# A change to a kernel

A Trainium2 kernel in Tile for eight cores. Each change is traced through the code before it is run; then its result is given, and at the end why.

## The inputs

From the reference program:

~~~python
D_MODEL = 1024
BATCH = 1
SEQ = 1024
DEPTH = 2
CHUNK = 64
NORM_EPS = 1e-6
A_HEAD_DIM = 64
A_WIDTH = D_MODEL // 2
A_HEADS = A_WIDTH // A_HEAD_DIM
A_DECAY_LORA = 64
A_ICLR_LORA = 64
A_VRES_LORA = 32
A_GATE_LORA = 128
A_GN_EPS = 64e-5
B_HEAD_DIM = 128
B_WIDTH = D_MODEL // 2
B_HEADS = B_WIDTH // B_HEAD_DIM
B_CONV = 4
EVEN_IN = 3 * A_WIDTH + 4 * B_WIDTH + 2 * B_HEADS
MIX_WIDTH = A_WIDTH + B_WIDTH
C_HEAD_DIM = 64
C_HEADS = D_MODEL // C_HEAD_DIM
C_WIDTH = C_HEADS * C_HEAD_DIM
C_WINDOW_CHUNKS = 8
C_MAX_REL = 256
D_FF = 4 * D_MODEL
PLE_DIM = 256
N_EVEN = (DEPTH + 1) // 2
N_ODD = DEPTH // 2
kernel_name = 'hybrid_rwkv7_gdn_chunkattn_trunk'
~~~

The reference program's inputs, by name, type and shape, before any split over the cores:

~~~text
x: bfloat16 [1, 1024, 1024]
p: bfloat16 [2, 1, 1024, 256]
norm_mix_g: bfloat16 [2, 1024]
norm_ffn_g: bfloat16 [2, 1024]
even_w_in: bfloat16 [1, 1024, 3592]
rwkv_mu_proj: bfloat16 [1, 3, 512]
rwkv_mu_lora: bfloat16 [1, 3, 1024]
rwkv_w0: bfloat16 [1, 512]
rwkv_w1: bfloat16 [1, 1024, 64]
rwkv_w2: bfloat16 [1, 64, 512]
rwkv_a0: bfloat16 [1, 512]
rwkv_a1: bfloat16 [1, 1024, 64]
rwkv_a2: bfloat16 [1, 64, 512]
rwkv_g1: bfloat16 [1, 1024, 128]
rwkv_g2: bfloat16 [1, 128, 512]
rwkv_k_k: bfloat16 [1, 512]
rwkv_k_a: bfloat16 [1, 512]
rwkv_r_k: bfloat16 [1, 8, 64]
rwkv_ln_g: bfloat16 [1, 512]
rwkv_ln_b: bfloat16 [1, 512]
rwkv_v_mu: bfloat16 [0, 1024]
rwkv_v0: bfloat16 [0, 512]
rwkv_v1: bfloat16 [0, 1024, 32]
rwkv_v2: bfloat16 [0, 32, 512]
gdn_conv_w: bfloat16 [1, 4, 1536]
gdn_a_log: bfloat16 [1, 4]
gdn_dt_bias: bfloat16 [1, 4]
gdn_norm_g: bfloat16 [1, 128]
even_w_out: bfloat16 [1, 1024, 1024]
attn_w_qkv: bfloat16 [1, 1024, 3072]
attn_q_g: bfloat16 [1, 64]
attn_k_g: bfloat16 [1, 64]
attn_rel_bias: bfloat16 [1, 16, 513]
attn_w_out: bfloat16 [1, 1024, 1024]
mlp_w1: bfloat16 [2, 1024, 4096]
mlp_w2: bfloat16 [2, 4096, 1024]
ple_w_proj: bfloat16 [2, 256, 1024]
ple_norm_g: bfloat16 [2, 1024]
ple_w_gate: bfloat16 [2, 1024, 1024]
~~~

## The kernel

This version passes the check below. Parts that the changes do not touch are left out, as marked.

~~~python
import math
import numpy as np
import concourse.bass as bass
from concourse import mybir
AF = mybir.ActivationFunctionType
ALU = mybir.AluOpType
AX = mybir.AxisListType
BF = mybir.dt.bfloat16
FH = mybir.dt.float16
F32 = mybir.dt.float32
FR = mybir.dt.float32r
ALL = [list(range(8))]
# ... lines 13 to 29 left out
    same = (t[:, None] // 64) == (t[None, :] // 64)
# ... lines 31 to 48 left out
class Emit:
    def __init__(self, tc, ins, outs):
        self.tc, self.nc, self.ins, self.outs = tc, tc.nc, ins, outs
# ... lines 52 to 60 left out
    def pst(self, shape=(128, 512), dt=F32):
        if self.psx is not None:
            self.flip ^= 1
            if self.flip:
                return self.psx.tile(list(shape), dt, name="ps", tag="psx")
        return self.psp.tile(list(shape), dt, name="ps", tag="ps")
    def piece(self, key, pool, gate=None):
        nc, ins = self.nc, self.ins
        nm, i, q = key
        t = pool.tile([128, 8, 1024], BF, name="wst", tag="wst")
        if gate is not None:
            nc.gpsimd.tensor_copy(t[0:1, 0, 0:1], gate)
        if nm == "wo0":
            for h in range(2):
                nc.sync.dma_start(out=t[h * 64:h * 64 + 64], in_=ins["even_w_out"][0, h * 512:h * 512 + 512, :].rearrange("(r p) n -> p r n", p=64))
            return t
        if nm == "w1":
            src = ins["mlp_w1"][i].rearrange("(k p) n -> p k n", p=128)[:, :, q * 1024:(q + 1) * 1024]
        elif nm == "w2":
            src = ins["mlp_w2"][i, q * 1024:(q + 1) * 1024, :].rearrange("(k p) n -> p k n", p=128)
        elif nm == "wg":
            src = ins["ple_w_gate"][i].rearrange("(k p) n -> p k n", p=128)
        else:
            src = ins["attn_w_out"][0].rearrange("(k p) n -> p k n", p=128)
        nc.sync.dma_start(out=t[:], in_=src)
        return t
# ... lines 87 to 97 left out
        ps = self.pst((128, 1024), FH)
# ... lines 99 to 103 left out
    def setup(self):
        nc, ins, cp = self.nc, self.ins, self.cp
# ... lines 106 to 109 left out
        ch = cp.tile([128, h.shape[1]], FH, name="ch")
# ... lines 111 to 116 left out
        self.id16 = ch[:, 0:128]
# ... lines 118 to 120 left out
        self.blk16 = ch[:, o:o + 128]
# ... lines 122 to 135 left out
    def bcast_row(self, pool, src, n, nm, eng=None):
# ... lines 137 to 139 left out
    def load_a(self, pa):
        nc, ins, pid = self.nc, self.ins, self.pid
        B, C1 = self.B, self.C1
# ... lines 143 to 146 left out
        wA = self.wA = pa.tile([128, 8, 322], BF, name="wA")
# ... lines 148 to 150 left out
        ld = nc.sync.dma_start
# ... lines 152 to 188 left out
        ld(out=wa2[0:64, 0:64], in_=ins["rwkv_w2"][0])
        ld(out=wa2[64:128, 64:128], in_=ins["rwkv_a2"][0])
        g2 = self.g2 = B.tile([128, 64], BF, name="g2")
        ld(out=g2[:], in_=ins["rwkv_g2"][0])
        wa0 = self.wa0 = B.tile([1, 4, 128], BF, name="wa0")
        for i, nm in enumerate(("rwkv_w0", "rwkv_a0")):
            ld(out=wa0[:, :, i * 64:i * 64 + 64], in_=ins[nm][0:1, :].unsqueeze(1).to_broadcast([1, 4, 64]))
        self.kaB = self.bcast_row(B, ins["rwkv_k_a"][0:1, :], 64, "kaB", nc.sync)
        self.rkB = self.bcast_row(B, ins["rwkv_r_k"][0], 64, "rkB", nc.sync)
        self.lngB = self.bcast_row(B, ins["rwkv_ln_g"][0:1, :], 64, "lngB", nc.sync)
# ... lines 199 to 204 stand in the diff
        for k in range(8):
            if eng == "v":
# ... lines 207 to 213 stand in the diff
        z = [pa.tile([128, 1027], FH, name=f"z{i}") for i in range(3)]
        z3 = pa.tile([128, 1025], FH, name="z3")
# ... lines 216 to 221 left out
        Bb = self.Bb = K.tile([128, 8, 2, 64], FH, name="Bb")
        Kb = self.Kb = K.tile([128, 8, 2, 64], FH, name="Kb")
        self.Kd = K.tile([128, 8, 2, 128], FH, name="Kd")
# ... lines 225 to 235 left out
        def scale(c):
# ... lines 237 to 297 left out
        def mix(j, h):
            zt, d = ((z3, self.rk), (z4, self.vg))[j]
            ps = self.pst()
            for i in range(4):
                t0 = (h * 4 + i) * 128
# ... lines 303 to 308 stand in the diff
                for k in range(8):
                    nc.tensor.matmul(pl[:, i * 128:(i + 1) * 128], w[:, k, i * 128:(i + 1) * 128], ho[:, k, o:o + 128], start=(o == 2 and k == 0), stop=(o == 1 and k == 7))
# ... lines 311 to 313 left out
        A.activation(tg[:], pl[:, 128:256], AF.Tanh, scale=0.5)
        V.tensor_copy(hm[64:128, 0:128], pl[64:128, 0:128])
        V.tensor_scalar(hm[:, 128:256], tg[:], 0.5, 0.5, op0=ALU.mult, op1=ALU.add)
        hid = self.hid = B.tile([128, 8, 256], FH, name="hid")
        with tc.collective(replica_groups=ALL, shared_outs=[hid[:]], sems=1) as cc:
            (recv,) = cc.sems
            inc = cc.remote_dma_broadcast_einops(hid[:], hm[:], remote_sem=recv, repeat="R p f -> S p R f")
# ... lines 321 to 345 left out
        def sumsq(i, hf):
            sq = pa.tile([128, 512], BF, name="gsq", tag="gsq", bufs=2)
            V.tensor_tensor(sq[:], s[i][:, hf * 512:hf * 512 + 512], s[i][:, hf * 512:hf * 512 + 512], op=ALU.mult)
            def mm():
                ps = self.pst()
                nc.tensor.matmul(ps[:], self.ones_bf[:], sq[:], start=True, stop=True)
                ln = self.lns[1 - i]
                A.activation(ln[:, hf, :], ps[:], AF.Ln, scale=0.25, bias=self.bias[:, 0:1])
            return mm
        r, k, v = self.rk[:, :, 0:64], self.rk[:, :, 64:128], self.vg[:, :, 0:64]
        self.V = v
# ... lines 357 to 385 stand in the diff
        ev[1]()
        conv(1, 1)
# ... lines 388 to 395 left out
                nc.tensor.matmul(psw[h][:, i * 128:(i + 1) * 128], hid[:, h * 4 + i, 0:128], self.wa2[:], start=False, stop=(i == 3), skip_group_check=True)
        psg = self.pst()
# ... lines 398 to 407 stand in the diff
        ev[0]()
        sgf = sg[:].rearrange("p c j -> p (c j)")
        pe = []
        for lhs in self.cr:
# ... lines 412 to 422 stand in the diff
        ps = self.pst()
        for c in range(8):
            nc.tensor.matmul(ps[:, c * 2:c * 2 + 2], z[2][0:66, 3 + c * 128:131 + c * 128], self.id16[0:66, 64:66], start=True, stop=True)
        psd = self.pst()
        for c in range(8):
            nc.tensor.matmul(psd[0:64, c * 2:c * 2 + 2], sg[:, c, :], self.co2r[:], start=True, stop=True)
# ... lines 429 to 432 left out
        V.tensor_scalar(y[:], ba[:, :, 1], al32[:, 1:2], None, op0=ALU.add)
        ny = C.tile([128, 8], F32, name="gny")
        V.scalar_tensor_tensor(ny[:], y[:], -1.0, y[:], op0=ALU.mult, op1=ALU.min)
        A.activation(eG[:], v3(pe[0][:]), AF.Exp)
        be = self.be = K.tile([128, 8], F32, name="be")
        A.activation(be[:], ba[:, :, 0], AF.Tanh, scale=0.5)
        A.activation(ny[:], ny[:], AF.Exp)
        ea = C.tile([128, 1], F32, name="gea")
        A.activation(ea[:], al32[:, 0:1], AF.Exp)
# ... lines 442 to 459 stand in the diff
        R16 = self.R16 = K.tile([64, 8, 128], FH, name="R16")
        A4 = K.tile([128, 8, 4, 128], FH, name="A4")
        self.ATr, self.Arb, Aak, self.Ark = [A4[:, :, i, :] for i in range(4)]
        BTs, pps = {}, {}
        def inner_t(c):
# ... lines 465 to 471 stand in the diff
                A.activation(BTs[c][:], ps[0:64, :], AF.Copy)
        def inner_m(c):
            BT = BTs[c]
            G.tensor_copy(R16[:, c, :], BT[:, 384:512].bitcast(F32))
            pm = self.pst()
            nc.tensor.matmul(pm[:, 0:256], BT[:, 0:128], BT[:, 256:512], start=True, stop=True)
            nc.tensor.matmul(pm[:, 256:512], BT[:, 128:256], BT[:, 256:512], start=True, stop=True)
# ... lines 479 to 492 left out
        nbe = self.nbe = K.tile([128, 8], F32, name="nbe")
# ... lines 494 to 509 left out
        def norm(i, hf):
            sl = slice(hf * 512, hf * 512 + 512)
# ... lines 512 to 521 left out
        E = self.gE = K.tile([128, 32], F32, name="gE")
# ... lines 523 to 548 left out
        for e in range(2):
            rr = slice(e * 64, e * 64 + 64)
            G.tensor_tensor(Kb[rr, :, e, :], k2[rr], eS[rr], op=ALU.mult)
        self.XR = XR = K.tile([128, 8, 128], FH, name="XR")
        G.tensor_copy(XR[:, :, 0:64], At[:].bitcast(F32))
        self.diagD = K.tile([64, 16, 64], F32, name="diagD")
        G.tensor_tensor(self.diagD[:], self.id16[0:64, 0:64].unsqueeze(1).to_broadcast([64, 16, 64]), D[:].unsqueeze(2).to_broadcast([64, 16, 64]), op=ALU.mult)
        bon = self.bon = B.tile([128, 8, 64], FH, name="bon")
        G.tensor_tensor(bon[:], r, k2[:], op=ALU.mult)
        ps = self.pst()
# ... lines 559 to 565 stand in the diff
        zs = []
        for i in range(5):
            zt = C.tile([128, 8, 128], FH, name="Z" + nm, tag="Z" + nm, bufs=2)
            zs.append(zt)
        nc.vector.tensor_tensor(TT[:], AT[:], self.m1.unsqueeze(1).to_broadcast([128, 8, 128]), op=ALU.mult)
        nc.vector.tensor_tensor(TT[:], TT[:], self.id16.unsqueeze(1).to_broadcast([128, 8, 128]), op=ALU.add)
        ps = self.pst((128, 1024), FH)
        for c in range(8):
            nc.tensor.transpose(ps[:, c * 128:(c + 1) * 128], TT[:, c, :], self.id16)
        nc.scalar.activation(T[:].rearrange("p c t -> p (c t)"), ps[:], AF.Copy)
        yield None
        for i, b in enumerate((2, 4, 8, 16, 32)):
            nb = 128 // (2 * b)
            Z = zs[i]
            v4 = lambda t, h: t[:].rearrange("p c (n two b) -> p c n two b", two=2, b=b)[:, :, :, h, :]
# ... lines 581 to 584 left out
            pv = lambda p: p[:].rearrange("p (c n b) -> p c n b", c=8, b=b)
            nc.vector.tensor_tensor(v4(Z, 0), pv(ps), self.zm[i].rearrange("p (n b) -> p n b", b=b).unsqueeze(1).to_broadcast([128, 8, nb, b]), op=ALU.mult)
            yield None
            if b < 32:
                pb = self.pst()
                for c in range(8):
                    sl = slice(c * 64, (c + 1) * 64)
                    nc.tensor.matmul(pb[:, sl], TT[:, c, :], v4(Z, 0)[:, c], start=True, stop=False)
                    nc.tensor.matmul(pb[:, sl], self.id16, v4(T, 0)[:, c], start=False, stop=True)
                nc.scalar.activation(v4(T, 0), pv(pb), AF.Copy)
# ... lines 595 to 602 stand in the diff
        nc = self.nc
        self.WU = WU = C.tile([128, 8, 128], FH, name="WU")
        for h in range(2):
            ps = self.pst()
# ... lines 607 to 613 stand in the diff
            ps = self.pst()
            for i in range(4):
                c = h * 4 + i
                nc.tensor.matmul(ps[0:64, i * 128:(i + 1) * 128], WU[:, c, 0:64], self.Bb[:, c].rearrange("p e j -> p (e j)"), start=True, stop=True)
            nc.vector.tensor_tensor(MT[:, h * 8:h * 8 + 8, :], self.diagD[:, h * 8:h * 8 + 8, :], ps[0:64, :].rearrange("p (c j) -> p c j", c=8), op=ALU.add)
            ps = self.pst()
            for i in range(4):
# ... lines 621 to 626 stand in the diff
        self.junk = C.tile([128, 64], BF, name="junkc")
        self.Ysum = C.tile([128, 8], F32, name="Ysum")
        self.Ysq = C.tile([128, 8], F32, name="Ysq")
        yield
    def rwkv_step(self, ch):
        nc = self.nc
        c, e = divmod(ch, 2)
# ... lines 634 to 646 stand in the diff
        if e == 1:
            nc.scalar.activation(self.Y[:, c, :], self.py[:], AF.Copy, accum_out=self.Ysum[:, c:c + 1])
            nc.scalar.activation(self.junk[:], self.py[:], AF.Square, accum_out=self.Ysq[:, c:c + 1])
    def post_prep(self, C):
        nc = self.nc
        B = self.B
        bc = lambda t: t[:].unsqueeze(1).to_broadcast([128, 8, 64])
        bon = self.bon
        nc.gpsimd.tensor_tensor(bon[:], bon[:], bc(self.rkB), op=ALU.mult)
        yield
        bs = B.tile([128, 8], F32, name="bs")
        nc.vector.tensor_reduce(bs[:], bon[:], axis=AX.X, op=ALU.add)
        self.G1 = G1 = B.tile([128, 8, 64], FH, name="G1")
        nc.gpsimd.tensor_tensor(G1[:], self.gg[:], bc(self.lngB), op=ALU.mult)
        yield
        self.BV = bv = B.tile([128, 8, 64], F32, name="bv")
        nc.gpsimd.tensor_tensor(bv[:], self.V, bs[:].unsqueeze(2).to_broadcast([128, 8, 64]), op=ALU.mult)
        self.SG = sg = B.tile([128, 8, 64], F32, name="sgate")
        nc.vector.scalar_tensor_tensor(sg[:], self.tgate[:], 1.0, self.gate, op0=ALU.add, op1=ALU.mult)
        ng = B.tile([128, 64], F32, name="ngh")
        nc.vector.tensor_scalar(ng[:], self.ngB[:], 0.5, None, op0=ALU.mult)
        yield
        nc.gpsimd.tensor_tensor(bv[:], bv[:], bc(self.lnbB), op=ALU.add)
        yield
        nc.gpsimd.tensor_tensor(bv[:], bv[:], self.gg[:], op=ALU.mult)
        yield
        nc.gpsimd.tensor_tensor(sg[:], sg[:], bc(ng), op=ALU.mult)
        yield
    def rwkv_out(self, C, h, dst):
        nc = self.nc
        cs = slice(h * 4, h * 4 + 4)
        sm, sq = self.Ysum[:, cs], self.Ysq[:, cs]
# ... lines 679 to 682 left out
        nc.vector.scalar_tensor_tensor(vr[:], sq, 1.0 / 64, vr[:], op0=ALU.mult, op1=ALU.subtract)
# ... lines 684 to 693 stand in the diff
        yield
    def gdn_pre(self, K, C):
        nc = self.nc
        qT, kT = self.qT, self.kT
        self.ATg = ATg = K.tile([128, 8, 128], FH, name="ATg")
        self.qkT = qkT = K.tile([128, 8, 128], FH, name="qkT")
        pk = [self.pst(), self.pst()]
        for c in range(8):
            t = slice(c * 128, (c + 1) * 128)
            nc.tensor.matmul(pk[c // 4][:, (c % 4) * 128:(c % 4) * 128 + 128], kT[:, t], kT[:, t], start=True, stop=True)
        for c in range(8):
            nc.vector.scalar_tensor_tensor(ATg[:, c, :], pk[c // 4][:, (c % 4) * 128:(c % 4) * 128 + 128], self.nbe[:, c:c + 1], self.Ds[:, c, :], op0=ALU.mult, op1=ALU.mult)
        yield
    def gdn_rows(self, K, C):
        nc = self.nc
        qT, kT, E, Kd, Dm, qkT = self.qT, self.kT, self.gE, self.Kd, self.Dm, self.qkT
        p3 = lambda p, n: p[:, 0:8 * n].rearrange("p (c j) -> p c j", c=8)
        b3 = lambda a, n: a.unsqueeze(2).to_broadcast([128, 8, n])
        self.XG = XG = K.tile([128, 8, 192], FH, name="XG")
        Kr = C.tile([128, 8, 128], FH, name="Kr")
        pk = self.pst((128, 1024), FH)
        for c in range(8):
            t = slice(c * 128, (c + 1) * 128)
# ... lines 717 to 723 stand in the diff
        yield
        pv = self.pst((128, 1024), FH)
        for c in range(8):
            nc.tensor.transpose(pv[:, c * 64:(c + 1) * 64], self.s2[:, c * 128:(c + 1) * 128], self.id16[0:64, 0:64])
        nc.scalar.activation(XG[:, :, 0:64], p3(pv, 64), AF.Copy, scale=0.5)
        yield
        pq = self.pst((128, 1024), FH)
        self.Qd = Qd = K.tile([128, 8, 128], FH, name="Qd")
# ... lines 732 to 734 left out
        for c in range(8):
            nc.scalar.activation(Qd[:, c, :], pq[:, c * 128:(c + 1) * 128], AF.Copy, scale=E[:, c:c + 1])
        yield
        nc.vector.tensor_tensor(Dm[:], Dm[:], self.le16.unsqueeze(1).to_broadcast([128, 8, 128]), op=ALU.mult)
        for h in range(2):
            p = self.pst()
            for i in range(4):
                t = slice((h * 4 + i) * 128, (h * 4 + i + 1) * 128)
# ... lines 743 to 748 stand in the diff
        for h in range(4):
            ps = self.pst()
# ... lines 751 to 793 stand in the diff
            nc.vector.tensor_tensor(self.dst_g[:, c, :], self.po[:], self.SG[:, c, :], op=ALU.mult)
            nc.scalar.activation(self.junk[:], self.po[:], AF.Square, accum_out=self.ossq[:, c:c + 1])
    def ffn(self, P, F, xr, gB, w1, w2, nm):
        nc = self.nc
        hn = P.tile([128, 1024], FH, name="hn", tag="hn")
        self.rms_rows(P, xr, gB, hn[:], "f" + nm)
# ... lines 800 to 814 left out
        pa, pb = self.pst(), self.pst()
# ... lines 816 to 821 left out
    def ple_load(self, i):
        nc, ins = self.nc, self.ins
        P = self.pp
        pt = P.tile([128, 256], BF, name="pt", tag="pt")
        nc.sync.dma_start(out=pt[:], in_=ins["p"][i, 0])
        wp = P.tile([128, 2, 1024], BF, name="wp", tag="wp")
        nc.sync.dma_start(out=wp[:], in_=ins["ple_w_proj"][i].rearrange("(k p) n -> p k n", p=128))
        pg = P.tile([128, 1024], BF, name="pg", tag="pg")
        nc.sync.dma_start(out=pg[:], in_=ins["ple_norm_g"][i:i + 1, :].to_broadcast([128, 1024]))
        return pt, wp, pg
    def ple_pre(self, i, ld):
        nc = self.nc
# ... lines 834 to 840 stand in the diff
        pT = P.tile([128, 256], FH, name="pT", tag="pT")
        nc.vector.tensor_copy(pT[:], ps[:, 0:256])
        pn = self.lp.tile([128, 1024], FH, name=f"pn{i}")
        ssq = P.tile([128, 2], F32, name="pssq", tag="pssq")
        p2 = [self.pst(), self.pst()]
        for n in range(2):
            for k in range(2):
                nc.tensor.matmul(p2[n][:], pT[:, k * 128:(k + 1) * 128], wp[:, k, n * 512:(n + 1) * 512], start=(k == 0), stop=(k == 1))
            junk = P.tile([128, 512], BF, name="junkp", tag="junkp")
            nc.scalar.activation(junk[:], p2[n][:], AF.Square, accum_out=ssq[:, n:n + 1])
        rs = P.tile([128, 1], F32, name="prs", tag="prs")
        nc.vector.tensor_tensor(rs[:], ssq[:, 0:1], ssq[:, 1:2], op=ALU.add)
        nc.vector.tensor_scalar(rs[:], rs[:], 4.0 / 1024, 4e-6, op0=ALU.mult, op1=ALU.add)
        nc.gpsimd.tensor_tensor(rs[:], rs[:], self.mhalf[:, 0:1], op=ALU.pow)
        for n in range(2):
            sl = slice(n * 512, (n + 1) * 512)
            nc.vector.scalar_tensor_tensor(pn[:, sl], p2[n][:], rs[:, 0:1], pg[:, sl], op0=ALU.mult, op1=ALU.mult)
        return pn
    def ple(self, P, xr, wg, pn):
# ... lines 860 to 864 left out
        for n in range(2):
# ... lines 866 to 869 left out
            sl = slice(n * 512, (n + 1) * 512)
# ... lines 871 to 873 left out
    def outproj(self, xr, yT, wo):
        nc = self.nc
        for n in range(2):
# ... lines 877 to 879 left out
            sl = slice(n * 512, (n + 1) * 512)
            nc.vector.tensor_tensor(xr[:, sl], xr[:, sl], ps[:], op=ALU.add)
    def attn_load(self):
        nc, ins, pid, cp, P = self.nc, self.ins, self.pid, self.lp, self.pp
        self.wa = cp.tile([128, 8, 384], BF, name="wa16")
        wsrc = ins["attn_w_qkv"][0].rearrange("(k p) n -> p k n", p=128)
        for i in range(3):
# ... lines 887 to 923 stand in the diff
        for i in range(2):
            o = P.tile([128, 1024], FH, name=f"aqk{i}")
            for hf in range(2):
# ... lines 927 to 929 left out
                sq = P.tile([128, 512], BF, name="asq", tag="asq", bufs=2)
                nc.scalar.activation(sq[:], ps[:], AF.Square)
# ... lines 932 to 943 left out
        V = P.tile([128, 8, 128], FH, name="aV")
# ... lines 945 to 950 left out
        for b in range(8):
# ... lines 952 to 954 left out
            for h in range(2):
# ... lines 956 to 967 left out
                pt = self.pst((128, 1024), FH)
# ... lines 969 to 972 left out
                po = self.pst()
# ... lines 974 to 976 left out
    def run(self):
        tc, nc, ins = self.tc, self.nc, self.ins
        from contextlib import ExitStack
        self.psx, self.flip = None, 0
        with ExitStack() as st:
            self.cp = cp = st.enter_context(tc.sbuf_pool(name="cp", bufs=1))
            self.psp = st.enter_context(tc.psum_pool(name="psp", bufs=4))
            if DEBUG:
                self.dbgp = st.enter_context(tc.sbuf_pool(name="dbgp", bufs=1))
            self.idbf = cp.tile([128, 128], BF, name="idbf")
            self.blkbf = cp.tile([128, 128], BF, name="blkbf")
            self.setup()
            with ExitStack() as sL, ExitStack() as sx:
# ... lines 990 to 1036 stand in the diff
                cc.wait_inc(recv, inc, acquire=[a2r[:]])
            with tc.sbuf_pool(name="wst2", bufs=4, reuse_waits="tile") as wB, tc.sbuf_pool(name="P", bufs=1, reuse_waits="tile") as P, tc.psum_pool(name="psa", bufs=2, reuse_waits="tile") as self.psa:
                g = a2r[0:1, 0, 0:1]
                w1_0 += [self.piece(("w1", 0, q), wB, g) for q in (2, 3)]
                w2_0 = [self.piece(("w2", 0, q), wB, g) for q in range(2)]
                s4 = P.tile([128, 4], F32, name="s4")
                s8 = P.tile([128, 8], F32, name="s8")
                nc.vector.tensor_tensor(s8[:].unsqueeze(2), a2r[:, :, 128:129], a2r[:, :, 128:129], op=ALU.mult)
                ss = s8[:].rearrange("p (h two) -> p h two", two=2)
                nc.vector.scalar_tensor_tensor(s4[:], ss[:, :, 0], 1e-6, ss[:, :, 1], op0=ALU.add, op1=ALU.add)
                nc.gpsimd.tensor_tensor(s4[:], s4[:], self.mhalf[:, 0:4], op=ALU.pow)
                yv = a2r[:, :, 64:128].rearrange("p (h two) d -> p h two d", two=2)
# ... lines 1049 to 1065 stand in the diff
                with tc.sbuf_pool(name="At", bufs=1, reuse_waits="tile") as A:
                    hn = P.tile([128, 1024], FH, name="hn", tag="hn")
                    ssq = P.tile([128, 1], F32, name="ssql1")
                    junk = P.tile([128, 1024], BF, name="junk", tag="junk")
                    nc.scalar.activation(junk[:], xr[:], AF.Square, accum_out=ssq[:])
                    nc.vector.tensor_scalar(ssq[:], ssq[:], 1.0 / 1024, 1e-6, op0=ALU.mult, op1=ALU.add)
                    nc.gpsimd.tensor_tensor(ssq[:], ssq[:], self.mhalf[:, 0:1], op=ALU.pow)
                    nc.vector.tensor_scalar(hn[:], xr[:], ssq[:, 0:1], None, op0=ALU.mult)
# ... lines 1074 to 1076 left out
                    with tc.collective(replica_groups=ALL, shared_outs=[hall[:]], sems=1) as cc:
                        (recv,) = cc.sems
                        inc = cc.remote_dma_broadcast_einops(hall[:].rearrange("p r k t -> p r (k t)"), hmine[:].rearrange("p k t -> p (k t)"), remote_sem=recv, repeat="R p f -> S p R f")
# ... lines 1080 to 1088 left out
                    with tc.collective(replica_groups=ALL, shared_outs=[orc[:]], sems=1) as cc:
                        (recv,) = cc.sems
                        inc = cc.remote_dma_broadcast_einops(orc[:], oat[:], remote_sem=recv, rearrange="R p S f -> S p R f")
# ... lines 1092 to 1097 left out
                with tc.sbuf_pool(name="F1", bufs=1, reuse_waits="tile") as F:
# ... lines 1099 to 1103 left out
                    with tc.collective(replica_groups=ALL, shared_outs=[xall[:]], sems=1) as cc:
                        (recv,) = cc.sems
                        inc = cc.remote_dma_broadcast_einops(xall[:], xo[:], remote_sem=recv, repeat="R p f -> S p R f")
# ... lines 1107 to 1110 left out
        ps = self.pst((128, 1024), FH)
# ... lines 1112 to 1116 left out
    def rwkv_steps(self, C, dst):
        out = iter(())
        for ch in range(16):
            self.rwkv_step(ch)
            yield
            next(out, None)
            if ch % 8 == 7:
                out = self.rwkv_out(C, ch // 8, dst)
                next(out)
        yield from out
    def gdn_steps(self):
        for ch in range(16):
            self.gdn_step(ch)
            yield
    @staticmethod
    def chain_of(first, *rest):
        yield from first
        for r in rest:
            yield from r()
    @staticmethod
    def drain(gens):
        last = [None] * len(gens)
        live = list(range(len(gens)))
        while live:
            for i in list(live):
                try:
                    last[i] = next(gens[i])
                except StopIteration:
                    live.remove(i)
        return last
def kernel(tc, ins, outs):
    Emit(tc, ins, outs).run()
~~~

## The check

Each version is built for the chip and then run in the instruction-level simulator with its race detector on. The run must end, and the outputs must be finite and agree with the reference within bounds. A version can fail by a data race, a semaphore race, a deadlock, NaN or inf, wrong values, a read of memory that it has not written, or a refusal by the build. The simulator fills memory that was never written with NaN and refuses most reads of bytes that still belong to an earlier tile. Tile gives a tile its slot at its first write; tiles of one tag take their slots in the order in which the code first writes them, while other ready work may be reordered; a deadlock over slots is found when the kernel is built. The race detector takes semaphore waits and drains, with what follows from them, as order. Queue order serves between TensorE's matmuls and transposes, except in the row-tile case below; on another engine it does not order a compute instruction's write after an earlier compute instruction's read, whatever the distance. It also counts as data races, when nothing orders them, two engines on one PSUM bank and 32-partition quadrant, reads included; two matmuls from different row tiles of one tiling mode into one bank and quadrant; and two Pool instructions in which different Q7 cores both read or both write the same 16 partitions, the cores being counted from each operand's start partition. A wait on an engine's compute instruction covers its earlier compute instructions. Most reads of SBUF or PSUM bytes last written under another tensor's name are refused, padding included.

## Change 1, to the kernel above

~~~diff
--- before.py
+++ after.py
@@ -199,6 +199,22 @@
         self.lnbB = self.bcast_row(B, ins["rwkv_ln_b"][0:1, :], 64, "lnbB", nc.sync)
         self.ngB = B.tile([128, 64], BF, name="ngB")
         ld(out=self.ngB[:], in_=ins["gdn_norm_g"][0:1, bass.ds((pid % 2) * 64, 64)].to_broadcast([128, 64]))
+    def rel_bias(self, P):
+        nc = self.nc
+        self.bm = [self.cp.tile([128, 640], BF, name=f"bm{h}") for h in range(2)]
+        for h in range(2):
+            rb = P.tile([1, 513], BF, name=f"rb{h}")
+            nc.sync.dma_start(out=rb[:], in_=self.ins["attn_rel_bias"][0, h:h + 1, :])
+            rv = P.tile([1, 768], BF, name=f"rv{h}")
+            nc.gpsimd.tensor_copy(rv[:, 0:383], rb[:, 512:513].to_broadcast([1, 383]))
+            nc.gpsimd.tensor_copy(rv[:, 383:768], rb[:, 128:513][:, ::-1])
+            sd = nc.dram_tensor(f"rvd{h}", [1, 768], BF)
+            nc.sync.dma_start(out=sd[:, :], in_=rv[:])
+            sk = nc.dram_tensor(f"rvs{h}", [128, 768], BF)
+            nc.sync.dma_start(out=sk[:, :], in_=sd[0:1, :].to_broadcast([128, 768]))
+            base = sk[:, :]
+            skew = bass.AP(base.tensor, 127, [[767, 128], [1, 640]])
+            nc.sync.dma_start(out=self.bm[h][:], in_=skew)
     def fold(self, w, a, b, eng="v"):
         nc = self.nc
         w16 = w[:].bitcast(FH)
@@ -207,7 +223,7 @@
                 nc.vector.tensor_scalar(w16[:, k, a:b], w[:, k, a:b], self.g0[:, k:k + 1], None, op0=ALU.mult)
             else:
                 nc.scalar.activation(w16[:, k, a:b], w[:, k, a:b], AF.Copy, scale=self.g32[:, k:k + 1])
-    def front(self, pa, K, C):
+    def front(self, pa, K, C, R):
         nc, tc, pid = self.nc, self.tc, self.pid
         B = self.B
         V, A, G = nc.vector, nc.scalar, nc.gpsimd
@@ -303,6 +319,7 @@
                 nc.tensor.matmul(ps[:, i * 128:(i + 1) * 128], zt[:, t0 + 1:t0 + 129], dm[:, 2 + j, :], start=True, stop=False)
                 nc.tensor.matmul(ps[:, i * 128:(i + 1) * 128], zt[:, t0:t0 + 128], dm[:, j, :], start=False, stop=True)
             V.tensor_copy(d[:, h * 4:h * 4 + 4, :].rearrange("p c t -> p (c t)"), ps[:])
+        self.rel_bias(pa)
         pl = self.pst()
         for i in range(2):
             for w, o in ((la, 2), (lb, 1)):
@@ -357,29 +374,29 @@
         self.gate = self.vg[:, :, 64:128]
         bc = lambda t: t[:].unsqueeze(1).to_broadcast([128, 8, 64])
         tt = lambda o, a, b, op: V.tensor_tensor(o, a, b, op=op)
-        t1 = C.tile([128, 8, 64], FH, name="t1")
+        t1 = R.tile([128, 8, 64], FH, name="t1")
         tt(t1[:], k, bc(self.kkB), ALU.mult)
-        sq = C.tile([128, 8, 64], F32, name="sq", tag="f2", bufs=2)
+        sq = R.tile([128, 8, 64], F32, name="sq", tag="f2", bufs=2)
         self.fold(self.wA, 0, 128, "a")
         A.activation(sq[:], t1[:], AF.Square)
         ev[0]()
-        rn = C.tile([128, 8], F32, name="rn")
+        rn = R.tile([128, 8], F32, name="rn")
         V.tensor_reduce(rn[:], sq[:], axis=AX.X, op=ALU.add)
         V.tensor_scalar(rn[:], rn[:], 1e-6, None, op0=ALU.add)
         G.tensor_tensor(rn[:], rn[:], self.mhalf[:, 0:8], op=ALU.pow)
         ev[1]()
         ev = [proj(w16, 0, 128, hf, z[0], 3) for hf in range(2)]
         self.fold(self.wA, 256, 322, "a")
-        kah = C.tile([128, 64], F32, name="kah")
+        kah = R.tile([128, 64], F32, name="kah")
         V.tensor_scalar(kah[:], self.kaB[:], 0.5, None, op0=ALU.mult)
-        kam = C.tile([128, 64], F32, name="kam")
+        kam = R.tile([128, 64], F32, name="kam")
         V.tensor_scalar(kam[:], self.kaB[:], -0.5, 1.0, op0=ALU.mult, op1=ALU.add)
         V.tensor_copy(self.le32r[:], self.le32)
         V.tensor_copy(self.id32r[:], self.id16)
         for d, m in zip(self.cr, (self.cle, self.clt, self.cgt)):
             V.tensor_copy(d[:], m)
         V.tensor_copy(self.co2r[:], self.co2)
-        kk = C.tile([128, 8, 64], FH, name="kk")
+        kk = R.tile([128, 8, 64], FH, name="kk")
         tt(kk[:], t1[:], rn[:].unsqueeze(2).to_broadcast([128, 8, 64]), ALU.mult)
         ev[0]()
         conv(1, 0)
@@ -398,10 +415,10 @@
         for c in range(8):
             nc.tensor.matmul(psg[:, c * 64:(c + 1) * 64], hid[:, c, 128:256], self.g2[:], start=True, stop=True)
         v3 = lambda ap: ap.rearrange("p (c j) -> p c j", c=8)
-        sgw = C.tile([128, 8, 128], F32, name="sgw")
+        sgw = R.tile([128, 8, 128], F32, name="sgw")
         for h in range(2):
             A.activation(sgw[:, h * 4:h * 4 + 4, :].rearrange("p c j -> p (c j)"), psw[h][:], AF.Tanh, scale=0.5)
-        sg = C.tile([128, 8, 64], FR, name="sg")
+        sg = R.tile([128, 8, 64], FR, name="sg")
         V.tensor_scalar(sg[:], sgw[:, :, 0:64], 0.5, 0.5, op0=ALU.mult, op1=ALU.add)
         tha = sgw[:, :, 64:128]
         ev = [proj(w16, 256, 66, 1, z[2], 3)]
@@ -412,11 +429,11 @@
             ps = self.pst()
             nc.tensor.matmul(ps[:], lhs[:], sgf, start=True, stop=True)
             pe.append(ps)
-        aa = C.tile([128, 8, 64], FH, name="aa")
+        aa = R.tile([128, 8, 64], FH, name="aa")
         V.tensor_scalar(aa[:], tha, 0.5, 0.5, op0=ALU.mult, op1=ALU.add)
-        bb = self.bb = C.tile([128, 8, 64], FH, name="bb")
+        bb = self.bb = R.tile([128, 8, 64], FH, name="bb")
         tt(bb[:], kk[:], aa[:], ALU.mult)
-        eG, eGn, eX, eS = [C.tile([128, 8, 64], F32, name=f"e{n}") for n in "GNXS"]
+        eG, eGn, eX, eS = [R.tile([128, 8, 64], F32, name=f"e{n}") for n in "GNXS"]
         A.activation(eX[:], v3(pe[1][:]), AF.Exp)
         A.activation(eGn[:], v3(pe[0][:]), AF.Exp, scale=-1.0)
         ba = B.tile([128, 8, 2], F32, name="ba")
@@ -442,18 +459,18 @@
         A.activation(eS[:], v3(pe[2][:]), AF.Exp)
         D = self.D = K.tile([64, 16], F32, name="D")
         A.activation(D[:], psd[0:64, 0:16], AF.Exp)
-        At = C.tile([128, 8, 64], FR, name="At")
+        At = R.tile([128, 8, 64], FR, name="At")
         V.scalar_tensor_tensor(At[:], kk[:], -1.0, eX[:], op0=ALU.mult, op1=ALU.mult)
-        Bt = C.tile([128, 8, 64], FR, name="Bt")
+        Bt = R.tile([128, 8, 64], FR, name="Bt")
         tt(Bt[:], bb[:], eGn[:], ALU.mult)
-        t2 = C.tile([128, 8, 64], F32, name="t2", tag="f2", bufs=2)
+        t2 = R.tile([128, 8, 64], F32, name="t2", tag="f2", bufs=2)
         tt(t2[:], tha, bc(kah), ALU.mult)
         tt(t2[:], t2[:], bc(kam), ALU.add)
-        k2 = self.k2 = C.tile([128, 8, 64], FH, name="k2")
+        k2 = self.k2 = R.tile([128, 8, 64], FH, name="k2")
         tt(k2[:], t2[:], k, ALU.mult)
-        Kt = C.tile([128, 8, 64], FR, name="Kt")
+        Kt = R.tile([128, 8, 64], FR, name="Kt")
         tt(Kt[:], k2[:], eGn[:], ALU.mult)
-        Rt = C.tile([128, 8, 64], FR, name="Rt")
+        Rt = R.tile([128, 8, 64], FR, name="Rt")
         tt(Rt[:], r, eG[:], ALU.mult)
         self.tgate = B.tile([128, 8, 64], FH, name="tgate")
         A.activation(self.tgate[:], self.gate, AF.Tanh, scale=0.5)
@@ -465,7 +482,7 @@
             pps[c] = ps = self.pst()
             for i, sx in enumerate((Bt, Kt, At, Rt)):
                 nc.tensor.matmul(ps[0:64, i * 128:(i + 1) * 128], sx[:, c, :], self.id32r[:], start=True, stop=True)
-            BTs[c] = C.tile([64, 512], FR, name="BT", tag="BT", bufs=4)
+            BTs[c] = R.tile([64, 512], FR, name="BT", tag="BT", bufs=4)
             if c % 2 and c > 2:
                 V.tensor_copy(BTs[c][:], ps[0:64, :])
             else:
@@ -559,7 +576,7 @@
         for c in range(8):
             nc.tensor.matmul(ps[:, c * 64:(c + 1) * 64], Aak[:, c], v[:, c, :], start=True, stop=True)
         A.activation(XR[:, :, 64:128], ps[:].rearrange("p (c j) -> p c j", c=8), AF.Copy)
-    def invert(self, C, AT, nm):
+    def invert(self, C, AT, nm, act):
         nc = self.nc
         TT = C.tile([128, 8, 128], FH, name="TT" + nm)
         T = C.tile([128, 8, 128], FH, name="T" + nm)
@@ -595,8 +612,14 @@
                 yield None
             pa = self.pst()
             for c in range(8):
-                nc.tensor.matmul(pa[:, c * 64:(c + 1) * 64], Z[:, c, :], v4(TT, 1)[:, c], start=True, stop=True)
-            nc.vector.tensor_tensor(v4(TT, 1), v4(TT, 1), pv(pa), op=ALU.add)
+                sl = slice(c * 64, (c + 1) * 64)
+                nc.tensor.matmul(pa[:, sl], Z[:, c, :], v4(TT, 1)[:, c], start=True, stop=not act)
+                if act:
+                    nc.tensor.matmul(pa[:, sl], self.id16, v4(TT, 1)[:, c], start=False, stop=True)
+            if act:
+                nc.scalar.activation(v4(TT, 1), pv(pa), AF.Copy)
+            else:
+                nc.vector.tensor_tensor(v4(TT, 1), v4(TT, 1), pv(pa), op=ALU.add)
             yield None
         yield TT
     def rwkv_mid(self, C, TT):
@@ -607,7 +630,7 @@
             for c in range(4):
                 nc.tensor.matmul(ps[:, c * 128:(c + 1) * 128], TT[:, h * 4 + c, :], self.XR[:, h * 4 + c, :], start=True, stop=True)
             nc.scalar.activation(WU[:, h * 4:h * 4 + 4, :].rearrange("p c t -> p (c t)"), ps[:], AF.Copy)
-        yield
+            yield
         self.MT = MT = C.tile([64, 16, 64], FH, name="MTr")
         self.QT = QT = C.tile([64, 8, 128], FH, name="QTr")
         for h in range(2):
@@ -621,6 +644,8 @@
                 c = h * 4 + i
                 nc.tensor.matmul(ps[0:64, i * 128:(i + 1) * 128], WU[:, c, 0:64], self.Arb[:, c, :], start=True, stop=True)
             nc.vector.tensor_tensor(QT[:, h * 4:h * 4 + 4, :], self.R16[:, h * 4:h * 4 + 4, :], ps[0:64, :].rearrange("p (c j) -> p c j", c=4), op=ALU.add)
+            if h == 0:
+                yield
         self.H = C.tile([64, 17, 64], FH, name="H")
         nc.vector.memset(self.H[:, 0, :], 0.0)
         self.Y = C.tile([128, 8, 64], F32, name="Y")
@@ -634,13 +659,13 @@
         r = slice(e * 64, e * 64 + 64)
         H = self.H
         if ch < 15:
-            ps = self.psc.tile([64, 64], F32, name="chr", tag="chr")
-            nc.tensor.matmul(ps[:], self.Bb[:, c, e, :], self.WU[:, c, 64:128], start=True, stop=False)
-            nc.tensor.matmul(ps[:], self.Kb[:, c, e, :], self.V[:, c, :], start=False, stop=False)
-            nc.tensor.matmul(ps[:], self.MT[:, ch, :], H[:, ch, :], start=False, stop=True)
-            nc.vector.tensor_copy(H[:, ch + 1, :], ps[:])
+            ps = self.pst()[0:64, 0:64]
+            nc.tensor.matmul(ps, self.Bb[:, c, e, :], self.WU[:, c, 64:128], start=True, stop=False)
+            nc.tensor.matmul(ps, self.Kb[:, c, e, :], self.V[:, c, :], start=False, stop=False)
+            nc.tensor.matmul(ps, self.MT[:, ch, :], H[:, ch, :], start=False, stop=True)
+            nc.vector.tensor_copy(H[:, ch + 1, :], ps)
         if e == 0:
-            self.py = self.psc.tile([128, 64], F32, name="py", tag="py")
+            self.py = self.psc.tile([128, 64], F32, name="py", tag="py", bufs=2)
             nc.tensor.matmul(self.py[:], self.Arb[:, c, :], self.WU[:, c, 64:128], start=True, stop=False, skip_group_check=True)
             nc.tensor.matmul(self.py[:], self.Ark[:, c, :], self.V[:, c, :], start=False, stop=False, skip_group_check=True)
         nc.tensor.matmul(self.py[r, :], self.QT[:, c, r], H[:, ch, :], start=False, stop=(e == 1), skip_group_check=True)
@@ -684,10 +709,13 @@
         nc.vector.tensor_scalar(vr[:], vr[:], 0.0, 64e-5, op0=ALU.max, op1=ALU.add)
         nc.gpsimd.tensor_tensor(vr[:], vr[:], self.mhalf[:, 0:4], op=ALU.pow)
         yield
+        yield
         nc.vector.tensor_tensor(mn[:], mn[:], vr[:], op=ALU.mult)
         for i in range(4):
             c = h * 4 + i
             nc.vector.tensor_scalar(self.Y[:, c, :], self.Y[:, c, :], vr[:, i:i + 1], mn[:, i:i + 1], op0=ALU.mult, op1=ALU.add)
+            if i % 2:
+                yield
         nc.vector.tensor_tensor(self.Y[:, cs, :], self.Y[:, cs, :], self.G1[:, cs, :], op=ALU.mult)
         yield
         nc.vector.tensor_tensor(dst[:, cs, :], self.Y[:, cs, :], self.BV[:, cs, :], op=ALU.add)
@@ -717,7 +745,9 @@
             nc.tensor.transpose(pk[:, t], kT[:, t], self.id16)
         nc.scalar.activation(Kr[:].rearrange("p c t -> p (c t)"), pk[:], AF.Copy)
         yield
-        nc.vector.tensor_tensor(XG[:, :, 64:192], p3(pk, 128), b3(E[:, 0:8], 128), op=ALU.mult)
+        nE = C.tile([128, 8], F32, name="nE")
+        nc.vector.tensor_scalar(nE[:], E[:, 0:8], -1.0, None, op0=ALU.mult)
+        nc.vector.tensor_tensor(XG[:, :, 64:192], p3(pk, 128), b3(nE[:], 128), op=ALU.mult)
         for e in range(2):
             rr = slice(e * 64, e * 64 + 64)
             nc.gpsimd.tensor_tensor(Kd[rr, :, e, :], Kr[rr], b3(E[:, 8:16], 128)[rr], op=ALU.mult)
@@ -743,6 +773,10 @@
                 nc.tensor.matmul(p[:, i * 128:(i + 1) * 128], kT[:, t], qT[:, t], start=True, stop=True)
             nc.vector.tensor_tensor(qkT[:, h * 4:h * 4 + 4, :].rearrange("p c t -> p (c t)"), p[:], Dm[:, h * 4:h * 4 + 4, :].rearrange("p c t -> p (c t)"), op=ALU.mult)
             yield
+        self.dG = dG = K.tile([128, 16, 128], FH, name="dG")
+        for e in range(2):
+            nc.gpsimd.tensor_tensor(dG[:].rearrange("p (c e) t -> p c e t", e=2)[:, :, e, :], self.id16.unsqueeze(1).to_broadcast([128, 8, 128]), b3(E[:, 16 + e * 8:24 + e * 8], 128), op=ALU.mult)
+            yield
     def gdn_mid(self, C, TT):
         nc = self.nc
         self.UW = UW = C.tile([128, 8, 192], FH, name="UW")
@@ -751,43 +785,50 @@
             for i in range(2):
                 c = h * 2 + i
                 nc.tensor.matmul(ps[:, i * 192:(i + 1) * 192], TT[:, c, :], self.XG[:, c, :], start=True, stop=True)
-            for i in range(2):
-                c = h * 2 + i
-                nc.scalar.activation(UW[:, c, 0:64], ps[:, i * 192:i * 192 + 64], AF.Copy, scale=self.be[:, c:c + 1])
-                nc.scalar.activation(UW[:, c, 64:192], ps[:, i * 192 + 64:(i + 1) * 192], AF.Copy, scale=self.nbe[:, c:c + 1])
-        yield
+            if h % 2:
+                for i in range(2):
+                    c = h * 2 + i
+                    nc.scalar.activation(UW[:, c, :], ps[:, i * 192:(i + 1) * 192], AF.Copy, scale=self.be[:, c:c + 1])
+                yield
+            else:
+                nc.vector.tensor_tensor(UW[:, h * 2:h * 2 + 2, :], ps[:, 0:384].rearrange("p (c j) -> p c j", c=2), self.be[:, h * 2:h * 2 + 2].unsqueeze(2).to_broadcast([128, 2, 192]), op=ALU.mult)
         self.MTg = MT = C.tile([128, 16, 128], FH, name="MTg")
         self.QTg = QT = C.tile([128, 8, 128], FH, name="QTg")
+        self.S = C.tile([128, 17, 64], FH, name="S")
+        nc.gpsimd.memset(self.S[:, 0, :], 0.0)
         for h in range(4):
             ps = self.pst()
-            for i in range(2):
-                c = h * 2 + i
-                nc.tensor.matmul(ps[:, i * 256:(i + 1) * 256], UW[:, c, 64:192], self.Kd[:, c].rearrange("p e j -> p (e j)"), start=True, stop=True)
             for i in range(4):
                 c, e = divmod(h * 4 + i, 2)
-                nc.vector.scalar_tensor_tensor(MT[:, h * 4 + i, :], self.id16, self.gE[:, 16 + e * 8 + c:17 + e * 8 + c], ps[:, i * 128:(i + 1) * 128], op0=ALU.mult, op1=ALU.add)
-        for h in range(2):
-            ps = self.pst()
-            for i in range(4):
-                c = h * 4 + i
-                nc.tensor.matmul(ps[:, i * 128:(i + 1) * 128], self.Qd[:, c, :], self.id16, start=True, stop=False)
-                nc.tensor.matmul(ps[:, i * 128:(i + 1) * 128], UW[:, c, 64:192], self.qkT[:, c, :], start=False, stop=True)
-            nc.scalar.activation(QT[:, h * 4:h * 4 + 4, :].rearrange("p c t -> p (c t)"), ps[:], AF.Copy)
-        self.S = C.tile([128, 17, 64], FH, name="S")
-        nc.vector.memset(self.S[:, 0, :], 0.0)
-        yield
+                nc.tensor.matmul(ps[:, i * 128:(i + 1) * 128], UW[:, c, 64:192], self.Kd[:, c, e, :], start=True, stop=False)
+                nc.tensor.matmul(ps[:, i * 128:(i + 1) * 128], self.id16, self.dG[:, h * 4 + i, :], start=False, stop=True)
+            o = MT[:, h * 4:h * 4 + 4, :].rearrange("p c t -> p (c t)")
+            if h % 2:
+                nc.vector.tensor_copy(o, ps[:])
+                yield
+            else:
+                nc.scalar.activation(o, ps[:], AF.Copy)
+            if h % 2 == 0:
+                q = h // 2
+                ps = self.pst()
+                for i in range(4):
+                    c = q * 4 + i
+                    nc.tensor.matmul(ps[:, i * 128:(i + 1) * 128], self.Qd[:, c, :], self.id16, start=True, stop=False)
+                    nc.tensor.matmul(ps[:, i * 128:(i + 1) * 128], UW[:, c, 64:192], self.qkT[:, c, :], start=False, stop=True)
+                nc.scalar.activation(QT[:, q * 4:q * 4 + 4, :].rearrange("p c t -> p (c t)"), ps[:], AF.Copy)
+                yield
     def gdn_step(self, ch):
         nc = self.nc
         c, e = divmod(ch, 2)
         r = slice(e * 64, e * 64 + 64)
         S, UW = self.S, self.UW
         if ch < 15:
-            ps = self.psc.tile([128, 64], F32, name="chg", tag="chg")
-            nc.tensor.matmul(ps[:], self.Kd[:, c, e, :], UW[:, c, 0:64], start=True, stop=False)
-            nc.tensor.matmul(ps[:], self.MTg[:, ch, :], S[:, ch, :], start=False, stop=True)
-            nc.vector.tensor_copy(S[:, ch + 1, :], ps[:])
+            ps = self.pst()[:, 0:64]
+            nc.tensor.matmul(ps, self.Kd[:, c, e, :], UW[:, c, 0:64], start=True, stop=False)
+            nc.tensor.matmul(ps, self.MTg[:, ch, :], S[:, ch, :], start=False, stop=True)
+            nc.vector.tensor_copy(S[:, ch + 1, :], ps)
         if e == 0:
-            self.po = self.psc.tile([128, 64], F32, name="po", tag="po")
+            self.po = self.psc.tile([128, 64], F32, name="po", tag="po", bufs=2)
             nc.tensor.matmul(self.po[:], self.qkT[:, c, :], UW[:, c, 0:64], start=True, stop=False, skip_group_check=True)
         nc.tensor.matmul(self.po[r, :], self.QTg[:, c, r], S[:, ch, :], start=False, stop=(e == 1), skip_group_check=True)
         if e == 1:
@@ -834,7 +875,7 @@
         P = self.pp
         pt, wp, pg = ld
         ph = P.tile([128, 256], FH, name="ph", tag="ph")
-        nc.gpsimd.tensor_copy(ph[:], pt[:])
+        nc.vector.tensor_copy(ph[:], pt[:])
         ps = self.pst((128, 1024), FH)
         for k in range(2):
             nc.tensor.transpose(ps[:, k * 128:(k + 1) * 128], ph[:, k * 128:(k + 1) * 128], self.id16)
@@ -887,37 +928,18 @@
             nc.sync.dma_start(out=self.wa[:, :, i * 128:(i + 1) * 128], in_=wsrc[:, :, bass.ds(i * 1024 + pid * 128, 128)])
         self.g1 = P.tile([128, 8], BF, name="g1a")
         self.qgb = P.tile([128, 2], BF, name="qgb")
-        self.rb = [P.tile([1, 513], BF, name=f"rb{h}") for h in range(2)]
         with nc.allow_non_contiguous_dma("small"):
-            nc.gpsimd.dma_start(out=self.g1[:], in_=ins["norm_mix_g"][1:2, :].rearrange("o (k p) -> p (o k)", p=128))
+            nc.sync.dma_start(out=self.g1[:], in_=ins["norm_mix_g"][1:2, :].rearrange("o (k p) -> p (o k)", p=128))
             for i, nm in enumerate(("attn_q_g", "attn_k_g")):
                 for h in range(2):
-                    nc.gpsimd.dma_start(out=self.qgb[h * 64:(h + 1) * 64, i:i + 1], in_=ins[nm][0:1, :].rearrange("o d -> d o"))
-        for h in range(2):
-            nc.gpsimd.dma_start(out=self.rb[h][:], in_=ins["attn_rel_bias"][0, h:h + 1, :])
+                    nc.sync.dma_start(out=self.qgb[h * 64:(h + 1) * 64, i:i + 1], in_=ins[nm][0:1, :].rearrange("o d -> d o"))
     def attn_weights(self):
         nc, cp, P = self.nc, self.lp, self.pp
         self.wa16 = self.wa[:].bitcast(FH)
         for k in range(8):
             nc.vector.tensor_scalar(self.wa16[:, k, :], self.wa[:, k, :], self.g1[:, k:k + 1], None, op0=ALU.mult)
         self.qkg = cp.tile([128, 2], F32, name="qkg")
-        nc.gpsimd.tensor_copy(self.qkg[:], self.qgb[:])
-        self.bm = [cp.tile([128, 640], BF, name=f"bm{h}") for h in range(2)]
-        for h in range(2):
-            rb = self.rb[h]
-            rv = P.tile([1, 768], BF, name=f"rv{h}")
-            nc.vector.tensor_copy(rv[:, 0:383], rb[:, 512:513].to_broadcast([1, 383]))
-            nc.vector.tensor_copy(rv[:, 383:768], rb[:, 128:513][:, ::-1])
-            sd = nc.dram_tensor(f"rvd{h}", [1, 768], BF)
-            nc.gpsimd.dma_start(out=sd[:, :], in_=rv[:])
-            sk = nc.dram_tensor(f"rvs{h}", [128, 768], BF)
-            nc.gpsimd.dma_start(out=sk[:, :], in_=sd[0:1, :].to_broadcast([128, 768]))
-            base = sk[:, :]
-            skew = bass.AP(base.tensor, 127, [[767, 128], [1, 640]])
-            bm = self.bm[h]
-            nc.gpsimd.dma_start(out=bm[:], in_=skew)
-            nc.vector.memset(bm[0:64, 576:640], -1e30)
-            nc.vector.memset(bm[64:128, 0:64], -1e30)
+        nc.vector.tensor_copy(self.qkg[:], self.qgb[:])
     def attention(self, P, hall, dst):
         nc = self.nc
         qk = []
@@ -990,47 +1012,64 @@
                 self.psx = sx.enter_context(tc.psum_pool(name="psx", bufs=4))
                 self.B = B = sL.enter_context(tc.sbuf_pool(name="B", bufs=1))
                 K = sL.enter_context(tc.sbuf_pool(name="K", bufs=1))
-                sC1 = ExitStack()
-                self.C1 = C1 = sC1.enter_context(tc.sbuf_pool(name="C1", bufs=1))
-                with tc.sbuf_pool(name="pa", bufs=1, side="right") as pa, tc.manual_schedule():
-                    self.front(pa, K, C1)
+                self.C1 = C1 = sL.enter_context(tc.sbuf_pool(name="C1", bufs=1))
+                with tc.sbuf_pool(name="R", bufs=1) as R, tc.sbuf_pool(name="pa", bufs=1, side="right") as pa, tc.manual_schedule():
+                    self.front(pa, K, C1, R)
                 self.lp = lp = st.enter_context(tc.sbuf_pool(name="lp", bufs=1, side="right", reuse_waits="tile"))
                 a2a = lp.tile([128, 8, 132], FH, name="a2a")
                 a2r = lp.tile([128, 8, 132], FH, name="a2r")
                 xr = lp.tile([128, 1024], F32, name="xr")
                 wA = st.enter_context(tc.sbuf_pool(name="wst", bufs=3, side="right", reuse_waits="tile"))
+                wo0 = self.piece(("wo0", 0, 0), wA)
+                w1_0 = [self.piece(("w1", 0, q), wA) for q in range(2)]
                 sI = ExitStack()
                 I = sI.enter_context(tc.sbuf_pool(name="I", bufs=1, side="right", reuse_waits="tile"))
                 sx.close()
                 self.psx = None
                 self.psc = sL.enter_context(tc.psum_pool(name="psc", bufs=1, reuse_waits="tile"))
+                C = sL.enter_context(tc.sbuf_pool(name="C", bufs=1, reuse_waits="tile"))
                 with tc.manual_schedule(engines=ENGS):
                     nc.gpsimd.memset(a2a[:, :, 129:132], 0.0)
-                    inv_r = self.invert(I, self.ATr, "r")
-                    next(inv_r)
-                    for _ in self.gdn_pre(K, C1):
-                        pass
-                    inv_g = self.invert(I, self.ATg, "g")
-                    TTr, TTg, _, _ = self.drain([inv_r, inv_g, self.gdn_rows(K, C1), self.post_prep(C1)])
-                    sC1.close()
-                    C = sL.enter_context(tc.sbuf_pool(name="C", bufs=1, reuse_waits="tile"))
+                    for h in range(2):
+                        nc.gpsimd.memset(self.bm[h][0:64, 576:640], -1e30)
+                        nc.gpsimd.memset(self.bm[h][64:128, 0:64], -1e30)
+                    res = {}
                     ssq = self.ossq = C.tile([128, 8], F32, name="ossq")
                     self.dst_g = a2a[:, :, 64:128]
-                    rw = self.chain_of(self.rwkv_mid(C, TTr), lambda: self.rwkv_steps(C, a2a[:, :, 0:64]))
-                    gd = self.chain_of(self.gdn_mid(C, TTg), lambda: self.gdn_steps())
-                    self.drain([rw, gd])
+                    def rw():
+                        for t in self.invert(I, self.ATr, "r", True):
+                            yield
+                        yield from self.rwkv_mid(C, t)
+                        yield from self.rwkv_steps(C, a2a[:, :, 0:64])
+                    def gd():
+                        yield
+                        yield from self.gdn_pre(K, C1)
+                        for t in self.invert(I, self.ATg, "g", False):
+                            yield
+                        yield from self.gdn_mid(C, t)
+                        yield from self.gdn_steps()
+                    def other():
+                        for _ in range(3):
+                            yield
+                        yield from self.gdn_rows(K, C1)
+                        yield from self.post_prep(C1)
+                    self.drain([rw(), gd(), other()])
                     nc.vector.tensor_scalar(ssq[:], ssq[:], 1.0 / 128, None, op0=ALU.mult)
                     nc.gpsimd.tensor_tensor(a2a[:, :, 128:129], ssq[:].unsqueeze(2), self.phalf[:].unsqueeze(2), op=ALU.pow)
-                tc.no_sync_barrier()
                 sP = ExitStack()
                 self.pp = sP.enter_context(tc.sbuf_pool(name="pp", bufs=1, side="right", reuse_waits="tile"))
                 xb = self.pp.tile([128, 1024], BF, name="xb", tag="pg")
                 nc.sync.dma_start(out=xb[:], in_=ins["x"][0, bass.ds(self.pid * 128, 128), :])
                 ld = self.ple_load(0)
                 self.attn_load()
-                wo0 = self.piece(("wo0", 0, 0), wA)
-                w1_0 = [self.piece(("w1", 0, q), wA) for q in range(2)]
                 gf = [self.bcast_row(lp, ins["norm_ffn_g"][i:i + 1, :], 1024, f"gf{i}", nc.sync) for i in range(2)]
+                tc.no_sync_barrier()
+                nc.vector.tensor_copy(self.idbf[:], self.id16)
+                nc.vector.tensor_copy(self.blkbf[:], self.blk16)
+                nc.vector.tensor_copy(xr[:], xb[:])
+                pn = [self.ple_pre(0, ld), None]
+                pn[1] = self.ple_pre(1, self.ple_load(1))
+                self.attn_weights()
             with tc.collective(replica_groups=ALL, shared_outs=[a2r[:]], sems=1) as cc:
                 (recv,) = cc.sems
                 inc = cc.remote_dma_broadcast_einops(a2r[:], a2a[:], remote_sem=recv, rearrange="R p S f -> S p R f")
@@ -1049,17 +1088,11 @@
                 nc.vector.tensor_tensor(yv, yv, s4[:].unsqueeze(2).unsqueeze(3).to_broadcast([128, 4, 2, 64]), op=ALU.mult)
                 yT = P.tile([128, 8, 128], FH, name="yT", tag="yT")
                 self.tr_blocks(a2r, yT)
-                nc.gpsimd.tensor_copy(xr[:], xb[:])
                 self.outproj(xr, yT, wo0)
                 w2_0 += [self.piece(("w2", 0, q), wA, g) for q in (2, 3)]
                 wg0 = self.piece(("wg", 0, 0), wA, g)
                 with tc.sbuf_pool(name="F0", bufs=1) as F:
                     self.ffn(P, F, xr[:], gf[0][:], w1_0, w2_0, "0")
-                nc.vector.tensor_copy(self.idbf[:], self.id16)
-                nc.vector.tensor_copy(self.blkbf[:], self.blk16)
-                pn = [self.ple_pre(0, ld), None]
-                pn[1] = self.ple_pre(1, self.ple_load(1))
-                self.attn_weights()
                 sP.close()
                 sI.close()
                 self.ple(P, xr, wg0, pn[0])
~~~

### Trace

1. The diff, in order.
   - New `rel_bias` in `front`: `bm0/bm1` move to `cp`; `rb`, `rv` go to `pa`; DMAs on sync, copies on Pool.
   - `front` takes pool `R`; many `C` tiles move to it.
   - `invert` gets `act`: an identity matmul plus ScalarE copy replaces a VectorE add.
   - `rwkv_mid`, `rwkv_out`: extra yields.
   - `rwkv_step`, `gdn_step`: `chr`/`chg` become slices of `pst()`; `py`, `po` get `bufs=2`.
   - `gdn_rows`: `nE` negates the K part of `XG`; new `dG` in `K`.
   - `gdn_mid`: `UW` scaled by `be`; the diagonal added through PE.
   - `ple_pre`, `attn_load`, `attn_weights`: engine changes, bias code removed.
   - `run`: `C1` lives through `sL`; pieces load early; three generators; `no_sync_barrier` moves below the `pp` loads; the `xr` copy and `ple_pre` move below that barrier.

2. `rel_bias`. `rv[:, 0:383]` and `rv[:, 383:768]` fill all 768 elements; `rb[:, 128:513]` has 385 and 383+385=768. The skew reads offset 127+767p+j: row 0 runs 127..766, row 127 ends at 127+97409+639=98175, within 128*768=98304. The later memsets on `bm` are now on Pool, on bf16 in SBUF, at partitions 0:64 and 64:128, so the two halves of one `bm` share no 16-partition group. The DMA writing `bm` precedes them in the code under the same tile. Closed.

3. Pool `R`. Are R tiles read after its pool closes? Printed later reads use `self.V`, `self.gate` and `gg`; `tgate` is `B.tile`, `bon` is `B.tile`, and `XR`, `R16`, `diagD` are K tiles. `self.bb` and `self.k2` have no printed reader outside `front`. `C` opens with `reuse_waits="tile"` over the freed bytes. `C1` now carries only `Kr`, `nE` (32 bytes per partition) and what front leaves there. Closed for printed lines; the space total cannot be formed.

4. `invert` with `act`. For c=0: `start=True, stop=False` into columns 0:64, then the identity with `start=False, stop=True`, giving Z^T·TT + TT. At c=1 the next start clears the bank's bits, but columns 0:64 are finished. At c=7 columns 448:512 end the 2 KiB bank. The Trainium skill's PSUM page says `first_mm` clears bits and not data, so finished groups keep their values. The ScalarE copy then rewrites `v4(TT, 1)`, the same tile the matmuls read, a dependency Tile follows. Closed.

5. PSUM banks. `psp` has 4. After `sx.close()`, `psc` holds `py` x2 and `po` x2, 4 banks; total 8. Each step's `ps` is filled and copied to `H` or `S` before its next yield, so no `ps` slot is kept across rounds. `py` at c=0 and c=1 takes slots 0 and 1; at c=2 slot 0 returns after the two activations at e=1. Closed.

6. Signs and indices in `gdn_mid`. Before: W part = (E·k through TT)·`nbe`; now (−E·k through TT)·`be`, equal if `nbe` is −`be`, whose defining line is left out but whose name and old use fit. `dG` view `(c e)` puts chunk ch=2c+e at E column 16+8e+c; the consumer reads `dG[:, h*4+i]` with `divmod(h*4+i, 2)`. For ch=5: c=2, e=1, column 26, the same as the old `16+e*8+c`. `id16.T @ dG` returns `dG`. In `QT`, q=0 runs at h=0 and q=1 at h=2, with all of `UW` already written. VectorE's `UW` read takes one PSUM input and `be` in SBUF. Closed.

7. Python order of the generators. Does `self.dG` exist before `gdn_mid`? `other` waits 3 rounds; the printed `gdn_rows` yields put `dG` near round 10. `gd` spends 1 round, then 1 for `gdn_pre`, then about 16 in `invert`, so `gdn_mid` starts near round 19. `SG` and `G1` appear near rounds 13 to 15, before the steps. The last item of `invert` is `TT`, kept in `t`. Closed.

8. Early `wst` pieces. `wo0` and two `w1` make three tiles in `bufs=3`; the next user of `wA` in the printed code comes after `outproj` reads `wo0`. These loads no longer stand behind the `pp` loads. Closed.

9. The moved barrier and the `pp` pool. `xb = self.pp.tile([128, 1024], BF, name="xb", tag="pg")`, and the pool has `bufs=1`. Then `ld = self.ple_load(0)` makes `pg = P.tile([128, 1024], BF, name="pg", tag="pg")` and writes it with `nc.sync.dma_start(out=pg[:], ...)`. So `xb` holds the single slot first, and `pg` may take it at its first write only once every access of `xb` is released. The only printed reader of `xb` is the copy to `xr`.

10. Where is that reader now? The old order was `tc.no_sync_barrier()`, then `xb`, `ple_load(0)`, and much later `nc.gpsimd.tensor_copy(xr[:], xb[:])`, with no such barrier between. The `pg` DMA could be placed after the Pool copy by reordering. The new order is `xb` load, `pg` load, `attn_load`, `gf`, `tc.no_sync_barrier()`, then `nc.vector.tensor_copy(xr[:], xb[:])`. The `pg` write lies before the barrier and the release of its slot after it.

11. Does another line free the slot earlier? No second buffer is declared, `ple_load` gives no `bufs`, and no printed line before the barrier reads `xb`. If the barrier keeps later instructions from being scheduled until earlier ones are, the chain is: `pg` DMA needs the slot; the slot needs the `xr` copy; the copy needs the barrier; the barrier needs the `pg` DMA. That is a cycle over slots, found while building. "No sync" suggests that no semaphores are emitted, which would not lift the scheduling order. If it ordered each engine alone, the VectorE copy could go ahead of the waiting DMA on sync. The Trainium skill does not say which, so this is strong but not certain.

12. The rest of the tail. `ple_load(1)` reuses tags `pt`, `wp`, `pg` after `ple_pre(0, ld)` has read them, all below the barrier. `attn_weights` reads `g1` and `qgb`, loaded above it. `pn` tiles are in `lp`. Closed.

13. Weighing. The arithmetic, banks and generator order close. The one open place is the single `pg` slot, now straddling the scheduling barrier; it would be met at build, before any run. Forecast: a deadlock over slots at build, with a pass if the barrier orders less than its place suggests.

Verdict before the run: it deadlocks (chance of passing: 33 in 100).

### Result

The version deadlocked.

~~~text
concourse.bass_interp.DeadlockException: Deadlock detected!
Tile pg_1977 (needed by I-1978, InstDMACopy from kernel.py::871) is waiting for a slot of tag 'pg' (without tag= or offset=, a tile's tag is its name) of pool 'pp' (bufs=1); all of that tag's slots are held by xb_1971.
If the tiles on a line above must be live at the same time, raise bufs= for their tag or give some of them another tag.
Core 0, ins I-1994, InstTileBarrier from kernel.py::1066 deadlocked waiting for instruction I-1978, InstDMACopy from kernel.py::871 to start in instruction I-1994
Core 0, ins I-1995, InstTensorCopy from kernel.py::1067 deadlocked waiting for instruction I-1994, InstTileBarrier from kernel.py::1066 to start in instruction I-1995
Core 0, ins I-1996, InstTensorCopy from kernel.py::1068 deadlocked waiting for instruction I-1994, InstTileBarrier from kernel.py::1066 to start in instruction I-1996
Core 0, ins I-1997, InstTensorCopy from kernel.py::1069 deadlocked waiting for instruction I-1994, InstTileBarrier from kernel.py::1066 to start in instruction I-1997
Core 0, ins I-1999, InstTensorCopy from kernel.py::878 deadlocked waiting for instruction I-1994, InstTileBarrier from kernel.py::1066 to start in instruction I-1999
Core 0, ins I-2001, InstMatmult from kernel.py::881 deadlocked waiting for instruction I-1999, InstTensorCopy from kernel.py::878 to complete in instruction I-2001
Core 0, ins I-2001, InstMatmult from kernel.py::881 deadlocked waiting for instruction I-1994, InstTileBarrier from kernel.py::1066 to start in instruction I-2001
Core 0, ins I-2002, InstMatmult from kernel.py::881 deadlocked waiting for instruction I-1999, InstTensorCopy from kernel.py::878 to complete in instruction I-2002
Core 0, ins I-2002, InstMatmult from kernel.py::881 deadlocked waiting for instruction I-2001, InstMatmult from kernel.py::881 to start in instruction I-2002
Core 0, ins I-2002, InstMatmult from kernel.py::881 deadlocked waiting 
~~~

## Trying a fix

Steps 9 to 11 found this fault: `xb_1971` holds the only `pg` slot, DMA I-1978 waits for it, barrier I-1994 for that DMA, and the `xr` copy I-1995 for the barrier. The repair moves that copy above the barrier; a separate slot would cost space.

~~~diff
--- before.py
+++ after.py
@@ -1061,4 +1061,5 @@
                 xb = self.pp.tile([128, 1024], BF, name="xb", tag="pg")
                 nc.sync.dma_start(out=xb[:], in_=ins["x"][0, bass.ds(self.pid * 128, 128), :])
+                nc.vector.tensor_copy(xr[:], xb[:])
                 ld = self.ple_load(0)
                 self.attn_load()
@@ -1067,5 +1068,4 @@
                 nc.vector.tensor_copy(self.idbf[:], self.id16)
                 nc.vector.tensor_copy(self.blkbf[:], self.blk16)
-                nc.vector.tensor_copy(xr[:], xb[:])
                 pn = [self.ple_pre(0, ld), None]
                 pn[1] = self.ple_pre(1, self.ple_load(1))
~~~

The copy needs only the `xb` load, so the `pg` slot comes free without the barrier and the cycle is gone. Tags `pt`, `wp` and `pg` are reused only below it, by `ple_load(1)`, after the printed reads. No slot or byte is added. What remains is a second fault that the build stop hid, such as a race in the interleaved chains. A pass is more likely than not. Chance of passing: 73 in 100.

The patched version passed the check.

The run confirms that moving the `xr` copy removes the cycle; it was not run on a chip. The patch cures the fault for the check and keeps the early loads. One number in the cause is false: "the `xr` copy I-1995" should be I-1997, since the `idbf` and `blkbf` copies come first. "Reused only below it" is also false for `pg`: `ple_load(0)` takes that slot above the barrier, after the `xb` copy has freed it, which is what the patch makes possible. The second fault that the try feared did not appear. The first `pg` load still waits for the `xb` load and copy, as it did before the change. A tag of its own for `xb` is another place to mend.

## Why change 1 failed

The deciding rule is that `tc.no_sync_barrier()` orders the scheduling across engines: it waits even for an instruction that still lacks a slot, and holds back those after it. It comes from the message. In the kernel before the change the same tag was shared, but the barrier came before the `xb` load, and no barrier is printed between the `pg` load and the `xr` copy, so the copy could free the slot.

On a chip. The build stops while the instructions are being ordered, so no program exists and nothing reaches a chip.

The trace in hindsight. The forecast was right, and steps 9 to 11 decided it. Step 10's "could be placed after the Pool copy by reordering" fits the pass of the kernel before the change.

The doubt in step 11, whether `no_sync_barrier` orders each engine alone, is settled: the barrier waits for a DMA on the sync queue, and the VectorE copies wait for the barrier as a whole.

Step 5's "no `ps` slot is kept across rounds" holds for the step functions, but not for `gdn_rows`, which fills `pk` from `pst()` and reads it again after a `yield`. Step 1's "move below that barrier" is loose, since the `xr` copy and `ple_pre` came after the barrier in the old order too; what is new is that the `pp` loads come before it. Step 6 rested on the left-out line that fills `nbe`; step 3 on printed readers only. The patched version passed with only the `xr` copy moved, so the closings of steps 2 to 4, 6 to 8 and 12, and the bank count of step 5, met no objection in the simulator.

To carry over. When a change moves a Tile barrier, or moves a tile's first write or last reader across one, list the tags that share slots: if all slots of a tag are held (with `bufs=1`, by a single tile), a further tile first written before the barrier cannot wait for a release that comes after it.
